# A change to a kernel

A Trainium2 kernel in raw Bass. Each change is traced through the code before it is run; then its result is given, and at the end why.

## The inputs

From the reference program:

~~~python
D_MODEL = 1024
BATCH = 1
SEQ = 256
DEPTH = 1
DEC_BATCH = 8
DEC_SEQ = 1
PAST_LEN = 2048
PAGE_SIZE = 128
GDN_HEADS = 8
GDN_DK = 128
GDN_DV = 128
QK_DIM = GDN_HEADS * GDN_DK
V_DIM = GDN_HEADS * GDN_DV
QKV_CH = 2 * QK_DIM + V_DIM
SHORT_CONV = 4
CHUNK = 64
CONF_CH = D_MODEL // 2
CONF_K = 31
N_EXPERTS = 32
TOP_K = 4
D_FF = D_MODEL
SWIGLU_LIMIT = 7.0
SWIGLU_ALPHA = 1.702
PLE_DIM = 256
NORM_EPS = 1e-6
LN_EPS = 1e-5
OFF_Q = 0
OFF_K = OFF_Q + QK_DIM
OFF_V = OFF_K + QK_DIM
OFF_Z = OFF_V + V_DIM
OFF_BETA = OFF_Z + V_DIM
OFF_A = OFF_BETA + GDN_HEADS
OFF_GLU = OFF_A + GDN_HEADS
OFF_GATE = OFF_GLU + 2 * CONF_CH
IN_COLS = OFF_GATE + 2 * D_MODEL
kernel_name = "hybrid_gdn_conformer_moe_step"
~~~

The reference program's inputs, by name, type and shape:

~~~text
x_prompt: float32 [1, 256, 1024]
x_sample: float32 [8, 1, 1024]
p_prompt: float32 [1, 1, 256, 256]
p_sample: float32 [1, 8, 1, 256]
state_gdn: float32 [1, 8, 8, 128, 128]
state_qkv_conv: float32 [1, 8, 3, 3072]
state_conf_conv: float32 [1, 8, 30, 512]
norm_mix: float32 [1, 1024]
w_in: float32 [1, 1024, 7184]
conv_qkv_w: float32 [1, 4, 3072]
a_log: float32 [1, 8]
dt_bias: float32 [1, 8]
gdn_norm: float32 [1, 128]
w_gdn_out: float32 [1, 1024, 1024]
conf_dw_w: float32 [1, 31, 512]
conf_dw_b: float32 [1, 512]
conf_ln_g: float32 [1, 512]
conf_ln_b: float32 [1, 512]
w_conf_out: float32 [1, 512, 1024]
w_out: float32 [1, 1024, 1024]
norm_ffn: float32 [1, 1024]
w_router: float32 [1, 1024, 32]
b_router: float32 [1, 32]
w_gate_up: float32 [1, 32, 1024, 2048]
b_gate_up: float32 [1, 32, 2048]
w_down: float32 [1, 32, 1024, 1024]
b_down: float32 [1, 32, 1024]
norm_ple: float32 [1, 1024]
w_ple_gate: float32 [1, 1024, 1024]
w_ple_proj: float32 [1, 256, 1024]
norm_final: float32 [1024]
~~~

## The kernel

This version passes the check below. Parts that the changes do not touch are left out, as marked.

~~~python
import concourse.bass as bass
from concourse import mybir
from contextlib import ExitStack
FP32 = mybir.dt.float32
FP32R = mybir.dt.float32r
INT32 = mybir.dt.int32
ALU = mybir.AluOpType
ACT = mybir.ActivationFunctionType
AX = mybir.AxisListType
P = 128
D = 1024
KD = D // P
TP, TS = 256, 8
T = TP + TS
H = 8
HIST = 3
CC = 512
CB = CC // P
CK = 31
QKV = 3 * D
OFF_Z, OFF_BETA, OFF_A, OFF_GLU, OFF_GATE = 3072, 4096, 4104, 4112, 5136
NE, TOPK = 32, 4
PLE = 256
NORM_EPS, LN_EPS = 1e-6, 1e-5
LIMIT, ALPHA = 7.0, 1.702
PARAM_DMAS, ROW_DMAS = 13, 6
CONSTS = 3
CAP = 64
SLOTS = 2 * CAP
PASSES = -(-T // CAP)
NO_RANKS = PASSES * CAP
MOST = T + CAP // 2
TB = 88
NTB = T // TB
CHUNK = 128
LEVELS = [2, 4, 8, 16, 32]
BIG = 3.0e38
FAR = 10000.0
CHUNK_COLS = 2048
RING = 12
RING_A = 3
WORK_SLOTS = 6
EXPERTS_EARLY = 32
CHUNKS = 12
PAIR_ROUNDS = 2 * CHUNKS // RING
SCATTER_BANKS = [4, 5, 6, 7, 2, 3, 6, 7]
EVEN = [(0, CAP), (1, CAP)]
FULL_CAP, SLIM_CAP = 96, 32
UNEVEN = [(0, FULL_CAP), (1, SLIM_CAP)]
TILES = {id(EVEN): [(0, 0, 64), (1, 64, 128)], id(UNEVEN): [(0, 0, 32), (0, 32, 64), (0, 64, 96), (1, 96, 128)]}
GROUPS = NE // 2
FREE = 4
UNEVEN_GROUPS = [5, 10]
FULL_AT = [2 * w for w in UNEVEN_GROUPS]
SLIM_AT = [2 * w + 1 for w in UNEVEN_GROUPS]
def kind_of(n):
    return UNEVEN if n in UNEVEN_GROUPS else EVEN
def runs(*also):
    cuts = sorted({0, 1, GROUPS - 1, GROUPS} | {w + i for w in UNEVEN_GROUPS for i in (0, 1)} | set(also))
    return [(lo, hi, kind_of(lo)) for lo, hi in zip(cuts, cuts[1:])]
QKV_ORDER = [(kind, 2 * g + j) for g in range(4) for kind in range(3) for j in range(2)]
PAIR_ORDER = ["qkv", "qkv", "qkv", "qkv", "qkv", "val", "sig", "qkv", "val", "sig",
              "qkv", "qkv", "z", "qkv", "z", "qkv", "z", "qkv", "z", "qkv",
              "ga", "gb", "ga", "gb", "ga", "gb", "ga", "gb"]
def _column_blocks():
    starts = {"val": OFF_GLU, "sig": OFF_GLU + CC, "z": OFF_Z, "ga": OFF_GATE, "gb": OFF_GATE + D}
    out, count = [], {}
    for what in PAIR_ORDER:
        for _ in range(2):
            i = count.get(what, 0)
            count[what] = i + 1
            if what == "qkv":
                kind, h = QKV_ORDER[i]
                out.append((what, i, kind * D + h * P))
            else:
                out.append((what, i, starts[what] + P * i))
    return out
BLOCKS = _column_blocks()
N_BLOCKS = len(BLOCKS)
BLOCK_OF = {(what, i): n for n, (what, i, _) in enumerate(BLOCKS)}
def proj_of(what, i):
    return f"proj{BLOCK_OF[(what, i)]}"
GDN_STARTS = [28, 61, 94, 127]
GDN_PLAN = [["nsq"], [], ["norm"], ["nexp", "bcast"], ["decay"], ["nrm"], [], ["mask"], ["scores"], ["tokens"], ["t1"],
            ["ad0"], ["dm0"], ["tr0", "skq0"], ["ad1"], ["dm1"], ["tr1", "srow0"], ["ad2"], ["dm2"], ["tr2", "kv0"],
            ["ad3"], ["dm3"], ["tr3", "skq1", "store0"], ["ad4"], ["dm4"], ["tr4", "srow1"], ["adl"], ["lt", "kv1"],
            ["vn0"], ["s1"], ["ks", "store1"], ["vn1"], ["s2", "o"], [], ["osq"], ["onorm"], ["oexp"], ["ofin"]]
GDN_JOBS = {"norm": ["n0", "n1", "n2", "n3"], "bcast": ["bcg0", "bcb0", "bcg1", "bcb1"],
            "scores": ["AT", "QK"], "tokens": ["kt", "vt"], "t1": ["T1"], "onorm": ["on0", "on1"]}
GDN_JOBS.update({x: [] for x in ("nsq", "nexp", "nrm", "decay", "mask", "store0", "store1", "osq", "oexp", "ofin")})
SAMPLE_STEPS = {f"{x}{j}": (x, j) for x in ("skq", "srow", "kv") for j in range(2)}
CONF_ROWS, TAILS, CONF_END = 22, 51, 48
CONF_STEPS = ["mean", "centre", "square", "var", "root", "scale", "affine", "sig", "silu"]
TAPS = {n: [1, 1, 1] for n in range(14, 40)}
TAPS.update({14: [0, 0, 2], 15: [2, 2, 2], 16: [2, 1, 1], 17: [2, 1, 2], 18: [2, 1, 1], 19: [2, 1, 1]})
TAPS.update({n: [2, 2, 2] for n in range(40, CONF_END)})
def _timetable():
    out = []
    for n in range(N_BLOCKS + 1):
        for third in range(3):
            out.append(("block", n, third))
            for g, start in enumerate(GDN_STARTS):
                if 0 <= 3 * n + third - start < len(GDN_PLAN):
                    out += [("gdn", g, step) for step in GDN_PLAN[3 * n + third - start]]
            if third == 1:
                if CONF_ROWS <= n < CONF_ROWS + 2:
                    out.append(("conf_rows", n - CONF_ROWS, 0))
                if TAILS <= n < TAILS + 6:
                    out.append(("tail", n - TAILS, 0))
            if 0 <= 3 * (n - CONF_END) + third < len(CONF_STEPS):
                out.append(("conf", CONF_STEPS[3 * (n - CONF_END) + third], 0))
            if n in TAPS:
                out.append(("conf_tap", n, third))
    return out
TIMETABLE = _timetable()
CONF_SLOTS = [(i[1], i[2]) for i in TIMETABLE if i[0] == "conf_tap" for _ in range(TAPS[i[1]][i[2]])]
assert len(CONF_SLOTS) >= CK * CB
SEMAPHORES = """consts x_loaded params_loaded ba_loaded late_loaded bd_loaded rows_loaded squares rstd_ready aT_ready
 act_order dve_order pool_order conv_ready silu_sig qkv_ready sample_acc sample_sig u_ready z_sig
 gates_in b_high bias_ready e1_ready sp_in ln_ready expa gT_ready esc_in esc_ready gcF_ready nsq nrstd nrm dec_diff
 dec_exp kb_ready kbg_ready DT0_ready osq_ready orstd_ready onorm_ready kq_ready sample_ready
 state_loaded0 state_loaded1 svn_ready os_ready sscaled state_stored0 state_stored1 sfin_stored
 masks_ready conf_done csq crstd caff csig cv_ready mix tail_stored nmax wexp gates
 selected rank inverse_norms inverse_ostd flag_ready xg_ready bd_filled bd_added outs x3 order_ready rank_moved""".split()
EXPERT_SEMAPHORES = """onehot gated selector gather_filled x_ready gate_in gate_sig hid ht_filled h_ready
 y_ready sc_filled sc_added pt_filled spread chunk_used dve_e pass_go""".split()
class Teller:
    def __init__(self, engine, sems, own):
        self.engine, self.sems, self.own = engine, sems, own
        self.count = {}
    def __call__(self, instruction, name=None):
        name = name or self.own
        self.count[name] = self.count.get(name, 0) + 1
        instruction.then_inc(self.sems[name], 1)
        self.engine.wait_ge(self.sems[name], self.count[name])
def build(nc, a, out):
    with ExitStack() as ctx:
        def sbuf(name, shape, dt=FP32):
            return ctx.enter_context(nc.sbuf_tensor(name, shape, dt))
        s = {n: ctx.enter_context(nc.semaphore(n)) for n in SEMAPHORES}
        first = {n: ctx.enter_context(nc.semaphore("e_" + n)) for n in EXPERT_SEMAPHORES}
        more = {n: ctx.enter_context(nc.semaphore("m_" + n)) for n in EXPERT_SEMAPHORES}
        loaded = [ctx.enter_context(nc.semaphore(f"slot_loaded_{i}")) for i in range(RING)]
        more_loaded = [ctx.enter_context(nc.semaphore(f"slot_loaded_more_{i}")) for i in range(RING)]
        filled = [ctx.enter_context(nc.semaphore(f"bank_filled_{i}")) for i in range(8)]
        drained = [ctx.enter_context(nc.semaphore(f"bank_drained_{i}")) for i in range(8)]
        def with_split_view(name, cols, split_name, shape):
            t = sbuf(name, [P, cols])
            at = nc.sbuf_base - 4 * cols
            return t, nc.alloc_sbuf_tensor_at(split_name, shape, FP32R, offset=at, align_bytes=32)
        ring = sbuf("ring", [P, RING, CHUNK_COLS])
        upper = ring[:, WORK_SLOTS:RING, :].rearrange("p s c -> p (s c)")
        def carve(base, start, *shape):
            n = 1
            for x in shape:
                n *= x
            v = base[:, start:start + n]
            if len(shape) == 2:
                v = v.rearrange("p (a b) -> p a b", a=shape[0])
            elif len(shape) == 3:
                v = v.rearrange("p (a b c) -> p a b c", a=shape[0], b=shape[1])
            return v
        qkvT = carve(upper, 0, 24, T)
        at = 24 * T
        lent_slots = ring[:, RING_A:WORK_SLOTS, :].rearrange("p s c -> p (s c)")
        def work_space(base, at):
            four = [carve(base, at + 512 * i, 4, P) for i in range(8)]
            kb, kbg, qg = (carve(base, at + 4096 + 528 * i, 2, T) for i in range(3))
            S1 = carve(base, at + 4096 + 1584, 2, P)
            nsq = carve(base, at + 4096, 4, T)
            nstd = carve(base, at, 4, T)
            return four + [kb, kbg, qg, S1, nsq, nstd]
# ... lines 173 to 188 left out
        CONF = CB * 286 + CB * 248
        lent, moe = with_split_view("lent", CONF + CB * T + 24 * (TS * HIST + 11) + KD * T, "moe", [P, 2 * D])
        conf = carve(lent, 0, CONF)
        cv = carve(lent, CONF, CB, T)
        hist = carve(lent, CONF + CB * T, 24, TS * HIST)
        tail = carve(lent, CONF + CB * T + 24 * TS * HIST, 24, 11)
        aT = carve(lent, CONF + CB * T + 24 * (TS * HIST + 11), KD, T)
        bias = moe[0:2 * NE, 0:2 * D]
        x_slots = carve(lent, 2 * D, KD, SLOTS)
        hT = carve(lent, 2 * D + KD * SLOTS, KD, SLOTS)
        up = carve(conf, 0, CB, 286)
        us = carve(conf, CB * 286, CB, TS, CK)
        conf_sq = carve(conf, 0, CB, T)
        pieces = carve(outputs, H * T, 5, T)
        raw = pieces[:, 0, :]
        acc = pieces[:, 1, :]
        sig = pieces[:, 2, :]
        xg = oT
        lq, sq_sum, sq_last = pieces[:, 0, :], pieces[:, 1, :], pieces[:, 2, :]
        sq = [pieces[:, 3, :], pieces[:, 4, :]]
        b_down = carve(outputs, H * T, D)[0:NE]
        vals = [pieces[:, 3, :], pieces[:, 4, :]]
        acc_odd = sbuf("acc_odd", [P, TP])
        accs = [acc[:, 0:TP], acc_odd[:]]
        sacc = sbuf("sacc", [P, 6, TS])
        stmp = sbuf("stmp", [P, 6, TS])
        par = sbuf("par", [P, 45])
        wconv = sbuf("wconv", [P, 4, 24])
        wdw = sbuf("wdw", [P, CK, CB])
        ident = sbuf("ident", [P, P])
        ones = sbuf("ones", [P, P])
        causal = sbuf("causal", [P, P])
        neg_first = sbuf("neg_first", [P, P])
        neg_mask = sbuf("neg_mask", [P, len(LEVELS) + 1, P])
        sel8 = sbuf("sel8", [H, H, P])
        eye4 = sbuf("eye4", [P, NE])
        eye2 = eye4[0:2 * NE, :]
        eye_order = sbuf("eye_order", [2 * NE, NE])
        order = sbuf("order", [1, NE], INT32)
        expert_of = sbuf("expert_of", [TB, 1])
        selector = sbuf("selector", [2 * NE, SLOTS], FP32R)
        rows8 = sbuf("rows8", [H, 2, T])
        betaT, gcF = rows8[:, 0, :], rows8[:, 1, :]
        gT, tmp8, tmp8b = acc[0:H], vals[0][0:H], vals[1][0:H]
        small8 = sbuf("small8", [H, 4])
        gbt = sbuf("gbt", [P, 4, H])
# ... lines 235 to 246 left out
        sfin = sbuf("sfin", [P, 2, P])
        qrow = sbuf("qrow", [CK - 1, 4 * P])
        pT = sbuf("pT", [P, 2, T])
        wr = sbuf("wr", [P, KD, NE])
# ... lines 251 to 255 left out
        at = [0]
        def small(*shape):
            v = carve(slots, at[0], *shape)
            n = 1
            for x in shape:
                n *= x
            at[0] += n + n % 2
            return v
# ... lines 264 to 267 left out
        ROWS = 2 * NTB + 2
# ... lines 269 to 277 left out
        before = small(TB)[0:TB]
# ... lines 279 to 283 left out
        bank = [ctx.enter_context(nc.psum_tensor(f"bank{i}", [P, 512], FP32)) for i in range(8)]
# ... lines 285 to 287 left out
        def plan(name, b):
            uses[name] = (b, count[b])
            count[b] += 1
# ... lines 291 to 294 left out
        for kind, n, x in TIMETABLE:
# ... lines 296 to 336 left out
        def to_fill(pe, name):
            b, k = uses[name]
            if k:
                pe.wait_ge(drained[b], k)
            return bank[b][:]
        def fill_done(name, instruction):
            instruction.then_inc(filled[uses[name][0]], 1)
        def to_drain(engine, name):
            b, k = uses[name]
            engine.wait_ge(filled[b], k + 1)
            return bank[b][:]
        def drain_sem(name):
            return drained[uses[name][0]]
        def wait_drained(engine, name):
            b, k = uses[name]
            engine.wait_ge(drained[b], k + 1)
        w_in = a["w_in"][0]
        def cols(w, c0, n=256):
            return w[:, c0:c0 + n].rearrange("(k p) c -> p k c", p=P)
# ... lines 356 to 358 left out
        for n, (kind, i) in enumerate(stream):
            first_use[(kind, i)] = n
        slot_fills = [len(range(i, len(stream), RING_A)) for i in range(RING_A)] + [0] * (RING - RING_A)
        def chunk_view(kind, slot):
            v = ring[:, slot, :]
            k = {"in": KD, "gdn": KD, "out": KD, "conf": CB, "down": 2}[kind]
            return v.rearrange("p (k c) -> p k c", k=k)
        def take_chunk(pe, kind, i):
            n = first_use[(kind, i)]
            pe.wait_ge(loaded[n % RING_A], 16 * (n // RING_A + 1))
            return chunk_view(kind, n % RING_A)
        def wait_used(engine, n):
            kind, i = stream[n]
            if kind == "in":
                name = f"proj{2 * n + 1}"
            else:
                name = {"conf": f"bb{4 * i + 3}", "gdn": f"ba{2 * i + 1}", "out": f"wo{2 * i + 1}"}[kind]
            to_drain(engine, name)
        def slot_of(c):
            c = c % RING
            return RING_A + c if c < RING - RING_A else (len(stream) + c - (RING - RING_A)) % RING_A
        def wait_chunk_used(sp, sm, at, c):
            sp.wait_ge(sm["chunk_used"], at * RING + (c + 1))
        block = ctx.enter_context(nc.Block())
        @block.sync
        def _(sp):
# ... lines 385 to 387 left out
            def load_chunk(e, c, slot, sems):
                if c < KD:
                    dst, src = ring[:, slot, :], w_gu[e, c * P:(c + 1) * P, :]
                else:
                    r = 2 * P * (c - KD)
                    dst = ring[:, slot, :].rearrange("p (k d) -> p k d", k=2)
                    src = w_dn[e, r:r + 2 * P, :].rearrange("(p k) d -> p k d", k=2)
                sp.dma_start(dst, src).then_inc(sems[slot], 16)
            def expert_at(pos):
                return sp.value_load(order[0:1, bass.ds(pos, 1)], min_val=0, max_val=NE - 1)
            def load_group(pos, at, sems, sm, skip_wait, first_chunk=0, known=False):
                experts = [pos, pos + 1] if known else [expert_at(pos), expert_at(pos + 1)]
                for i in range(first_chunk, 2 * CHUNKS):
                    if i >= RING or not skip_wait:
                        wait_chunk_used(sp, sm, at, i - RING)
                    load_chunk(experts[i % 2], i // 2, slot_of(i), sems)
# ... lines 404 to 425 left out
            for c in range(RING - RING_A, RING):
                wait_used(sp, len(stream) - RING + c)
                load_chunk(c % 2, c // 2, slot_of(c), loaded)
            load_group(0, 0, loaded, first, True, RING, known=True)
# ... lines 430 to 453 left out
        def q_of(g, j):
            return qkvT[:, 6 * g + j, :]
        def k_of(g, j):
            return qkvT[:, 6 * g + 2 + j, :]
        def v_of(g, j):
            return qkvT[:, 6 * g + 4 + j, :]
        def chunk(v, c):
            return v[:, c * CHUNK:(c + 1) * CHUNK]
        @block.tensor
        def _(pe):
# ... lines 464 to 478 left out
            def sum_squares(name, n):
                x = aT if n == 1 else zT
                b = to_fill(pe, name)
                for k in range(KD):
                    pe.wait_ge(s["squares"], KD * (n - 1) + k + 1 + (n > 1))
                    last = mm(b[:, 0:T], ones[:], x[:, k, :], start=k == 0, stop=k == KD - 1)
                fill_done(name, last)
            def wait_block(n, k):
                pe.wait_ge(s["aT_ready"], KD * (n - 1) + k + 1)
            sum_squares("rms1", 1)
            pe.wait_ge(s["rows_loaded"], 16 * ROW_DMAS)
            R = TS * HIST
# ... lines 491 to 533 left out
            def products4(name, lhs, rhs):
                b = to_fill(pe, name)
                for i in range(4):
                    last = mm(b[:, i * P:(i + 1) * P], lhs(i), rhs(i), start=True, stop=True)
                fill_done(name, last)
            def transposes4(name, src):
                b = to_fill(pe, name)
                for i in range(4):
                    last = tr(b[:, i * P:(i + 1) * P], src(i), ident[:])
                fill_done(name, last)
            def gdn_step(g, step):
                def name(x):
                    return f"{x}.{g}"
# ... lines 547 to 588 left out
                elif step == "lt":
                    wait_drained(pe, name("adl"))
                    wait_drained(pe, name(f"tr{len(LEVELS) - 1}"))
                    products4(name("lt"), lambda i: M[:, i, :], lambda i: DT[:, i, :])
                elif step in ("vn0", "vn1"):
# ... lines 594 to 651 left out
            for kind, n, x in TIMETABLE:
# ... lines 653 to 666 left out
                elif kind == "conf_rows":
                    pe.wait_ge(s["u_ready"], 8)
                    bb = to_fill(pe, f"crow{n}")
                    for i in range(CB):
                        if n == 0:
                            last = tr(bb[0:30, i * P:(i + 1) * P], up[:, i, 256:286], ident[:])
                        else:
                            last = tr(bb[0:TS, i * P:(i + 1) * P], us[:, i, :, CK - 1], ident[:])
                    fill_done(f"crow{n}", last)
                elif kind == "tail":
                    wait_drained(pe, proj_of("qkv", 22))
                    wait_drained(pe, proj_of("qkv", 23))
                    bb = to_fill(pe, f"tail{n}")
                    for i in range(4):
                        m = QKV_ORDER.index(divmod(4 * n + i, H))
                        last = tr(bb[0:11, i * P:(i + 1) * P], tail[:, m, :], ident[:])
                    fill_done(f"tail{n}", last)
                elif kind == "conf" and n == "mean":
                    pe.wait_ge(s["conf_done"], 1)
                    bb = to_fill(pe, "cmu")
                    for i in range(CB):
                        last = mm(bb[:, 0:T], ones[:], cv[:, i, :], start=i == 0, stop=i == CB - 1)
                    fill_done("cmu", last)
                elif kind == "conf" and n == "var":
                    pe.wait_ge(s["csq"], 1)
                    bb = to_fill(pe, "cvar")
                    for i in range(CB):
                        last = mm(bb[:, 0:T], ones[:], conf_sq[:, i, :], start=i == 0, stop=i == CB - 1)
                    fill_done("cvar", last)
            def dense(name, kind, per, n_k, rhs):
                for i in range(KD):
                    w = take_chunk(pe, kind, i // per)
                    b = to_fill(pe, f"{name}{i}")
                    o = P * (i % per)
                    for k in range(n_k):
                        last = mm(b[:, 0:T], w[:, k, o:o + P], rhs(k), start=k == 0, stop=k == n_k - 1)
                    fill_done(f"{name}{i}", last)
            pe.wait_ge(s["cv_ready"], 1)
            dense("bb", "conf", 4, CB, lambda k: cv[:, k, :])
            pe.wait_ge(s["onorm_ready"], 5)
            dense("ba", "gdn", 2, H, lambda k: oT[:, k, :])
            pe.wait_ge(s["mix"], KD)
            def tokens_of(k):
                pe.wait_ge(s["xg_ready"], k + 1)
                for j in range(NTB):
                    name = f"hm{2 * j + k // 4}"
                    b = to_fill(pe, name) if k % 4 == 0 else bank[uses[name][0]][:]
                    x = tr(b[0:TB, (k % 4) * P:(k % 4 + 1) * P], xg[:, k, j * TB:(j + 1) * TB], ident[:])
                    if k % 4 == 3:
                        fill_done(name, x)
            def keep_warm(b, n):
                for _ in range(n):
                    mm(b[:, 0:T], ones[:], xg[:, 0, :], start=True, stop=True)
            def raw_logits(b, k):
                q = slice(NE * (k % 4), NE * (k % 4 + 1))
                return mm(b[q, 0:T], wr[:, k, :], xg[:, k, :], start=k < 4, stop=k >= 4)
# ... lines 723 to 764 left out
            def gather(sm, n):
                pe.wait_ge(sm["onehot"], n + 1)
                for h in range(2):
                    for i in range(4):
                        k = 4 * h + i
                        for j in range(NTB):
                            last = mm(aux[h][:, i * SLOTS:(i + 1) * SLOTS], hm_tok[0:TB, j, k * P:(k + 1) * P],
                                      onehot[:, j, :], start=j == 0, stop=j == NTB - 1)
                    last.then_inc(sm["gather_filled"], 1)
            def wait_loaded(sems, prefilled, at, i):
                slot = slot_of(i)
                pe.wait_ge(sems[slot], at * 16 + 16 * (i // RING + 1 + prefilled[slot]))
            def down_bias(i):
                if i >= 2:
                    pe.wait_ge(s["bd_added"], i - 1)
                mm(aux[i % 2][:, 0:T], b_down[:, i * P:(i + 1) * P], gatesT[:],
                   start=True, stop=True).then_inc(s["bd_filled"], 1)
# ... lines 782 to 841 left out
            def gated_by_slot(sm, n, first):
                pe.wait_ge(sm["gated"], n + 1)
                if not first:
                    pe.wait_ge(sm["sc_added"], n * KD - KD + 5)
                for j in range(NTB):
                    last = tr(bank[2][0:SLOTS, j * TB:(j + 1) * TB], gated[:, j, :], ident[0:TB, 0:TB])
                last.then_inc(sm["pt_filled"], 1)
            def scatter(sm, n, i0, i1):
                for i in range(i0, i1):
                    mm(bank[SCATTER_BANKS[i]][:, 0:T], y[:, i * P:(i + 1) * P], spread,
                       start=True, stop=True).then_inc(sm["sc_filled"], 1)
            def last_scatter(sm, end):
                pe.wait_ge(sm["y_ready"], end * 2)
                pe.wait_ge(sm["spread"], end)
                pe.wait_ge(sm["sc_added"], (end - 1) * KD)
                scatter(sm, end - 1, 0, 6)
                pe.wait_ge(sm["sc_added"], (end - 1) * KD + 4)
                scatter(sm, end - 1, 6, 8)
# ... lines 860 to 914 left out
        def _(act):
            tell = Teller(act, s, "act_order")
            A = nc.scalar.activation
            def out_of(instruction, name):
                instruction.then_inc(drain_sem(name), 1)
                wait_drained(act, name)
            def load(dst, src, name):
                act.dma_start(dst, src).then_inc(s[name], 16)
# ... lines 923 to 946 left out
            act.dma_start(out[6][0, :, 0:HIST - 1, :], a["state_qkv_conv"][0, :, 1:HIST, :]).then_inc(s["outs"], 16)
            act.dma_start(out[7][0, :, 0:CK - 2, :], a["state_conf_conv"][0, :, 1:CK - 1, :]).then_inc(s["outs"], 16)
            out_of(nc.scalar.copy(par[:], to_drain(act, "par0")[:, 0:45]), "par0")
            b = to_drain(act, "par1")
# ... lines 951 to 960 left out
            def squares(dst, wait):
                for k in range(KD):
                    wait(k)
                    A(dst[:, k, :], xT[:, k, :], ACT.Square).then_inc(s["squares"], 1)
            def root(dst, name, scale, e=0):
                act.wait_ge(s["consts"], CONSTS)
                b = to_drain(act, name)
                out_of(A(dst, b[:, 0:T], ACT.Sqrt, bias=eps[:, e:e + 1], scale=scale), name)
            def log(dst, name, scale):
                b = to_drain(act, name)
                out_of(A(dst, b[:, 0:T], ACT.Ln, bias=eps[:, 0:1], scale=scale), name)
# ... lines 972 to 987 left out
            def gdn_step(g, step):
                def name(x):
                    return f"{x}.{g}"
                AT, Dm, DT, M, QKT, kd, vb, dec, kb, kbg, qg, S1, nsq, nstd = work[g % 2]
                vn, osq = M, kb
                if g and step in ("nsq", "decay"):
                    j = 0 if step == "nsq" else 1
                    act.wait_ge(s[f"state_stored{j}"], 16 * g)
                    load(st[:, j, :, :], state_in[2 * g + j], f"state_loaded{j}")
                if step == "norm":
                    for i in range(4):
                        log(nstd[:, i, :], name(f"n{i}"), 1.0)
                elif step == "nexp":
                    tell(A(nstd[:], nstd[:], ACT.Exp, scale=-0.5), "inverse_norms")
                elif step == "onorm":
                    for j in range(2):
                        log(ostd[:, j, :], name(f"on{j}"), 1.0 / P)
                elif step == "oexp":
                    tell(A(ostd[:], ostd[:], ACT.Exp, scale=-0.5), "inverse_ostd")
                elif step == "decay":
                    if g:
                        act.wait_ge(s["sscaled"], 2 * g)
                        act.wait_ge(s["os_ready"], 2 * g)
                        act.wait_ge(s["kbg_ready"], 2 * g)
                    for j in range(2):
                        b = to_drain(act, name(f"bcg{j}"))
                        act.wait_ge(s["dec_diff"], 4 * g + 2 * j + 2)
                        out_of(A(eg[:, j, :], b[:, 0:T], ACT.Exp), name(f"bcg{j}"))
                    tell(A(dec[:], dec[:], ACT.Exp), "dec_exp")
                elif step == "tokens":
                    for job, dst, col in (("kt", kd, esc[:, 0:2, :]), ("vt", vb, gbt[:, 2:4, :])):
                        b = to_drain(act, name(job))
                        for i in range(4):
                            h = 2 * g + i // 2
                            x = A(dst[:, i, :], b[:, i * P:(i + 1) * P], ACT.Copy, scale=col[:, i % 2, h:h + 1])
                            if i == 3:
                                out_of(x, name(job))
                elif step == "t1":
                    out_of(nc.scalar.copy(Dm[:].rearrange("p i c -> p (i c)"), to_drain(act, name("T1"))), name("T1"))
                elif step[:2] == "tr":
                    out_of(nc.scalar.copy(DT[:].rearrange("p i c -> p (i c)"), to_drain(act, name(step))), name(step))
                elif step in ("vn0", "vn1"):
                    c = int(step[2])
                    b = to_drain(act, name(step))
                    out_of(nc.scalar.copy(vn[:, c:4:2, :], b[:, 0:2 * P].rearrange("p (j v) -> p j v", j=2)), name(step))
                elif step == "s1":
                    b = to_drain(act, name(step))
                    out_of(nc.scalar.copy(S1[:], b[:, 0:2 * P].rearrange("p (j v) -> p j v", j=2)), name(step))
                elif step == "o":
                    b = to_drain(act, name(step))
                    out_of(nc.scalar.copy(oT[:, 2 * g:2 * g + 2, 0:TP], b[:].rearrange("p (j t) -> p j t", j=2)), name(step))
                elif step == "osq":
                    wait_drained(act, name("s2"))
                    act.dma_start(out[2][0, 0, 2 * g:2 * g + 2].rearrange("j k v -> k j v"), sfin[:]).then_inc(s["sfin_stored"], 16)
                elif step in ("store0", "store1"):
                    j = int(step[5])
                    h = 2 * g + j
                    wait_drained(act, f"kv0.{h}")
                    wait_drained(act, f"kv1.{h}")
                    act.dma_start(state_out[h], st[:, j, :, :]).then_inc(s[f"state_stored{j}"], 16)
            n_rows = 0
            for kind, n, x in TIMETABLE:
                if kind == "block" and x == 0:
# ... lines 1051 to 1063 left out
                    if what == "val":
                        if i >= 2:
                            act.wait_ge(s["u_ready"], 2 * (i - 1))
                        out_of(nc.scalar.copy(vals[i % 2], b[:, 0:T]), name)
                    elif what == "sig":
                        if i:
                            act.wait_ge(s["u_ready"], 2 * i)
                        else:
                            act.wait_ge(s["aT_ready"], KD)
# ... lines 1073 to 1086 left out
                    elif what == "z":
                        if i:
                            wait_drained(act, proj_of("z", i - 1))
                        else:
                            act.wait_ge(s["u_ready"], 8)
                        tell(A(rstd[:], b[:, 0:T], ACT.Sigmoid), "z_sig")
                    else:
# ... lines 1094 to 1097 left out
                elif kind in ("conf_rows", "tail"):
# ... lines 1099 to 1112 left out
                    else:
                        act.dma_start(out[7][0, :, CK - 2, :], qrow[0:TS, :]).then_inc(s["tail_stored"], 16)
                        n_rows += 1
                elif kind == "conf" and n == "var":
# ... lines 1117 to 1124 left out
            for k in range(KD):
                wait_drained(act, f"wo{k}")
                A(xg[:, k, :], xT[:, k, :], ACT.Copy, scale=par[:, 8 + k:9 + k]).then_inc(s["xg_ready"], 1)
                if k == 1:
                    act.wait_ge(s["bd_loaded"], 16 * 2)
# ... lines 1130 to 1145 left out
            def four(v, h):
                return v[:, 4 * h:4 * h + 4, :].rearrange("p k c -> p (k c)")
            def gathered(sm, n):
                for h in range(2):
                    act.wait_ge(sm["gather_filled"], n * 2 + h + 1)
                    nc.scalar.copy(four(x_slots, h), aux[h][:]).then_inc(sm["x_ready"], 1)
            def outputs_of(sm, n, used):
                act.wait_ge(sm["chunk_used"], used)
                for h in range(2):
                    nc.scalar.copy(y[:, 512 * h:512 * (h + 1)], bank[4 + h][:]).then_inc(sm["y_ready"], 1)
            def group(sm, n, used, first, last_one):
                if not first:
                    outputs_of(sm, n - 1, used)
                for h in range(2):
                    act.wait_ge(sm["gate_in"], n * 2 + h + 1)
                    A(gsig[:, 512 * h:512 * (h + 1)], gbuf[:, 512 * h:512 * (h + 1)], ACT.Sigmoid,
                      scale=ALPHA).then_inc(sm["gate_sig"], 1)
                if not last_one:
                    gathered(sm, n + 1)
                for h in range(2):
                    act.wait_ge(sm["ht_filled"], n * 2 + h + 1)
                    nc.scalar.copy(four(hT, h), bank[h][:]).then_inc(sm["h_ready"], 1)
# ... lines 1168 to 1210 left out
        def _(dve):
            v = nc.vector
            tell = Teller(dve, s, "dve_order")
            def out_of(instruction, name):
                instruction.then_inc(drain_sem(name), 1)
                wait_drained(dve, name)
# ... lines 1217 to 1220 left out
            def norm(name, gain):
                wait_drained(dve, name)
                tell(v.reciprocal(rstd[:], rstd[:]))
                for k in range(KD):
                    i = v.scalar_tensor_tensor(aT[:, k, :], xT[:, k, :], par[:, gain + k:gain + k + 1], rstd[:], ALU.mult, ALU.mult)
                    i.then_inc(s["aT_ready"], 1)
            wait_drained(dve, "par0")
            norm("rms1", 0)
            for i in range(2):
# ... lines 1230 to 1256 left out
            def four(x):
                return x[:].rearrange("p i c -> p (i c)")
            def bank4(b):
                return b[:].rearrange("p (i c) -> p i c", i=4)
            def each4(x):
                return x.unsqueeze(1).broadcast_to([P, 4, P])
            def gdn_step(g, step):
                def name(x):
                    return f"{x}.{g}"
# ... lines 1266 to 1331 left out
            def sample_step(g, step, j):
                h = 2 * g + j
                if step == "skq":
# ... lines 1335 to 1343 left out
                    tell(v.tensor_tensor(sv[:, 3, :], sv[:, 3, :], sv[:, 2, :], ALU.mult))
                    tell(v.tensor_tensor(oT[:, h, TP:T], sv[:, 1, :], sv[:, 3, :], ALU.add), "os_ready")
                elif step == "srow":
                    b = to_drain(dve, f"srow.{h}")
                    tell(v.tensor_copy(krow[:], b[0:TS, 0:P]))
                    out_of(v.tensor_tensor(vbd[:], b[0:TS, P:2 * P].unsqueeze(1).broadcast_to([TS, TS, P]),
                                           ident[0:TS, 0:TS].unsqueeze(2).broadcast_to([TS, TS, P]), ALU.mult), f"srow.{h}")
                else:
                    dve.wait_ge(s["sscaled"], h + 1)
                    for i in range(2):
                        b = to_drain(dve, f"kv{i}.{h}")
                        x = st[:, j, 4 * i:4 * i + 4, :]
                        out_of(v.tensor_tensor(x, x, b[:].rearrange("p (i v) -> p i v", i=4), ALU.add), f"kv{i}.{h}")
            def conv_taps(i, first_tap, end):
                wait_drained(dve, proj_of("qkv", i))
                x = accs[i % 2]
                for t in range(first_tap, end):
                    tell(v.scalar_tensor_tensor(x, raw[:, t:t + TP], wconv[:, t, i:i + 1], x, ALU.mult, ALU.add),
                         "conv_ready" if t == HIST - 1 else None)
            def sample_conv(g):
                b = slice(6 * g, 6 * g + 6)
                hh = hist[:, b, :].rearrange("p m (b t) -> p m b t", t=HIST)
                def w(t):
                    return wconv[:, t, b].unsqueeze(2).broadcast_to([P, 6, TS])
                tell(v.tensor_tensor(sacc[:], hh[:, :, :, 0], w(0), ALU.mult))
                for t in range(1, 4):
                    src = hh[:, :, :, t] if t < 3 else tail[:, b, HIST:11]
                    tell(v.tensor_tensor(stmp[:], src, w(t), ALU.mult))
                    tell(v.tensor_tensor(sacc[:], sacc[:], stmp[:], ALU.add), "sample_acc" if t == 3 else None)
            def conf_taps(first_tap, n):
                for t in range(first_tap, min(first_tap + n, CK * CB)):
                    i, tap = divmod(t, CK)
                    x, w = cv[:, i, 0:TP], wdw[:, tap, i:i + 1]
                    if tap == 0:
                        tell(v.tensor_scalar(x, up[:, i, 0:TP], w, par[:, 32 + i:33 + i], ALU.mult, ALU.add))
                        p = vals[0][:, 0:TS * CK].rearrange("p (b t) -> p b t", b=TS)
                        tell(v.tensor_tensor(p, us[:, i, :, :], wdw[:, :, i].unsqueeze(1).broadcast_to([P, TS, CK]), ALU.mult))
                        tell(v.tensor_reduce(cv[:, i, TP:T], p, AX.X, ALU.add))
                        tell(v.tensor_scalar(cv[:, i, TP:T], cv[:, i, TP:T], par[:, 32 + i:33 + i], None, ALU.add))
                    else:
                        tell(v.scalar_tensor_tensor(x, up[:, i, tap:tap + TP], w, x, ALU.mult, ALU.add),
                             "conf_done" if t == CK * CB - 1 else None)
            def over_blocks(x):
                return x.unsqueeze(1).broadcast_to([P, CB, T])
            for kind, n, x in TIMETABLE:
                if kind == "block" and n:
                    what, i, _ = BLOCKS[n - 1]
                    before, j = BLOCKS[n - 2][:2] if n >= 2 else (None, 0)
                    earlier, m = BLOCKS[n - 3][:2] if n >= 3 else (None, 0)
                    name = f"proj{n - 1}"
                    if x == 0 and what == "sig":
                        wait_drained(dve, name)
                        wait_drained(dve, proj_of("val", i))
                        if i == 0:
                            dve.wait_ge(s["consts"], CONSTS)
                        tell(v.tensor_tensor(up[:, i, 30:286], vals[i % 2][:, 0:TP], rstd[:, 0:TP], ALU.mult), "u_ready")
                        tell(v.tensor_tensor(us[:, i, :, CK - 1], vals[i % 2][:, TP:T], rstd[:, TP:T], ALU.mult), "u_ready")
                    elif x == 0 and what == "z":
                        dve.wait_ge(s["z_sig"], i + 1)
# ... lines 1403 to 1409 left out
                    if x >= 1 and what == "qkv":
                        if i == 0 and x == 1:
                            wait_drained(dve, "par1")
                            wait_drained(dve, "par2")
                        conv_taps(i, *((0, 2) if x == 1 else (2, 3)))
                    if x == 2 and before == "qkv" and j % 6 == 5:
                        sample_conv(j // 6)
                elif kind == "gdn":
                    gdn_step(n, x)
                elif kind == "conf_tap" and (n, x) in CONF_SLOTS:
                    conf_taps(CONF_SLOTS.index((n, x)), CONF_SLOTS.count((n, x)))
                elif kind == "conf":
                    if n == "mean":
                        b = to_drain(dve, "cmu")
                        out_of(v.tensor_scalar(vals[0], b[:, 0:T], 1.0 / CC, None, ALU.mult), "cmu")
                    elif n == "centre":
                        tell(v.tensor_tensor(cv[:], cv[:], over_blocks(vals[0]), ALU.subtract))
# ... lines 1427 to 1492 left out
            PER = 4
            def half(x, h):
                return x[:, 512 * h:512 * (h + 1)]
            def sides(kind, pos):
                at = 0
                for x, cap in kind:
                    yield pos + x, slice(at, at + cap), cap
                    at += cap
            def make_selector(sm, eye, kind, pos):
                for at, side, cap in sides(kind, pos):
                    x = v.tensor_copy(selector[:, side], eye[:, bass.ds(at, 1)].broadcast_to([2 * NE, cap]))
                x.then_inc(sm["selector"], 1)
            def make_onehot(sm, n, kind, pos, low=0):
                for at, side, cap in sides(kind, pos):
                    x = v.tensor_tensor(onehot[:, :, side],
                                        iota[:, bass.ds(low, cap)].unsqueeze(1).broadcast_to([TB, NTB, cap]),
                                        rank[:, :, bass.ds(at, 1)].broadcast_to([TB, NTB, cap]), ALU.is_equal)
                x.then_inc(sm["onehot"], 1)
                dve.wait_ge(sm["onehot"], n + 1)
            def make_gated(sm, kind, pos):
                for at, side, cap in sides(kind, pos):
                    x = v.tensor_tensor(gated[:, :, side], onehot[:, :, side],
                                        gates[:, :, bass.ds(at, 1)].broadcast_to([TB, NTB, cap]), ALU.mult)
                x.then_inc(sm["gated"], 1)
            def group(sm, n, pos, kind, after, low, first, last_one, end=False):
                at = n * PAIR_ROUNDS
                own = [0]
                def then(x, wait=True):
                    own[0] += 1
                    x.then_inc(sm["dve_e"], 1)
                    if wait:
                        dve.wait_ge(sm["dve_e"], n * PER + own[0])
# ... lines 1525 to 1533 left out
                if end:
                    dve.wait_ge(sm["sc_added"], n * KD - KD)
                    for i in range(KD):
                        dve.wait_ge(s["bd_filled"], i + 1)
                        v.tensor_tensor(xT[:, i, :], xT[:, i, :], bank[6 + i % 2][:, 0:T], ALU.add).then_inc(s["bd_added"], 1)
                    dve.wait_ge(s["bd_added"], KD)
                dve.wait_ge(sm["chunk_used"], at * RING + 2 * KD)
                for h in range(2):
                    v.tensor_scalar(half(gbuf, h), bank[h][:], LIMIT, None, ALU.min).then_inc(sm["gate_in"], 1)
                for h in range(2):
                    then(v.tensor_scalar(half(ubuf, h), bank[2 + h][:], LIMIT, -LIMIT, ALU.min, ALU.max), h == 1)
# ... lines 1545 to 1554 left out
            def add_back(sm, n, i0, i1):
                for i in range(i0, i1):
                    dve.wait_ge(sm["sc_filled"], n * KD + (i + 1))
                    v.tensor_tensor(xT[:, i, :], xT[:, i, :], bank[SCATTER_BANKS[i]][:, 0:T], ALU.add).then_inc(sm["sc_added"], 1)
            make_onehot(first, 0, EVEN, 0)
            make_selector(first, eye2, EVEN, 0)
# ... lines 1561 to 1569 left out
            def each_row(x):
                return x[:, FREE:].unsqueeze(1).broadcast_to([TB, ROWS, left])
# ... lines 1572 to 1603 left out
            with dve.If(most > CAP):
                dve.wait_ge(first["sc_added"], GROUPS * KD)
                for i, pos in enumerate(FULL_AT):
                    ranks = rank[:, :, pos:pos + 1]
                    in_full, below = moved[:, 0:NTB, i:i + 1], moved[:, NTB:2 * NTB, i:i + 1]
                    v.tensor_scalar(in_full, ranks, FAR + CAP, FAR, ALU.is_ge, ALU.mult).then_inc(s["rank_moved"], 1)
                    v.tensor_scalar(below, ranks, FAR + FULL_CAP, None, ALU.is_lt).then_inc(s["rank_moved"], 1)
                    dve.wait_ge(s["rank_moved"], 4 * i + 2)
                    v.tensor_tensor(in_full, in_full, below, ALU.mult).then_inc(s["rank_moved"], 1)
                    dve.wait_ge(s["rank_moved"], 4 * i + 3)
                    v.tensor_tensor(ranks, ranks, in_full, ALU.add).then_inc(s["rank_moved"], 1)
                    dve.wait_ge(s["rank_moved"], 4 * i + 4)
                for i, pos in enumerate(SLIM_AT):
                    ranks = rank[:, :, pos:pos + 1]
                    v.tensor_scalar(ranks, ranks, float(CAP - SLIM_CAP), None, ALU.add).then_inc(s["rank_moved"], 1)
                    dve.wait_ge(s["rank_moved"], 4 * len(FULL_AT) + i + 1)
                dve.sem_inc(more["pass_go"], 1)
                with dve.Fori(1, PASSES) as j:
# ... lines 1622 to 1641 left out
        def _(pool):
# ... lines 1643 to 1660 left out
            tell(g_.affine_select(out=x, in_=x, compare_op=ALU.not_equal, fill=-1.0, base=0,
                                  pattern=[[-2, P // 2]], channel_multiplier=1))
            tell(g_.memset(neg_mask[:], 0.0))
            for lv, side in enumerate(LEVELS + [P // 2]):
                n = P // (2 * side)
                x = neg_mask[:, lv, :].rearrange("p (a b i) -> p a b i", a=n, b=2)[:, :, 0, :]
                tell(g_.memset(x, -1.0))
                tell(g_.affine_select(out=x, in_=x, compare_op=ALU.is_ge, fill=0.0, base=-side,
                                      pattern=[[-2 * side, n], [0, side]], channel_multiplier=1))
                tell(g_.affine_select(out=x, in_=x, compare_op=ALU.is_ge, fill=0.0, base=2 * side - 1,
                                      pattern=[[2 * side, n], [0, side]], channel_multiplier=-1),
                     "masks_ready" if lv == len(LEVELS) else None)
            def gdn_step(g, step):
                AT, Dm, DT, M, QKT, kd, vb, dec, kb, kbg, qg, S1, nsq, nstd = work[g % 2]
                vn, osq = M, kb
                qk4 = qkvT[:, 6 * g:6 * g + 4, :]
                if step == "nsq":
                    pool.wait_ge(s["qkv_ready"], 6 * (g + 1))
                    pool.wait_ge(s["sample_ready"], g + 1)
                    if g >= 2:
                        wait_drained(pool, f"o.{g - 2}")
                        wait_drained(pool, f"s2.{g - 2}")
                        for j in range(2):
                            to_drain(pool, f"on{j}.{g - 2}")
                    tell(g_.tensor_tensor(nsq[:], qk4, qk4, ALU.mult), "nsq")
                elif step == "nrm":
                    pool.wait_ge(s["kb_ready"], 2 * (g + 1))
                    for j in range(2):
                        wait_drained(pool, f"bcg{j}.{g}")
                    tell(g_.tensor_tensor(kbg[:], kb[:], eg[:], ALU.mult), "kbg_ready")
                    tell(g_.tensor_tensor(qg[:], qkvT[:, 6 * g:6 * g + 2, :], eg[:], ALU.mult), "kbg_ready")
                elif step == "osq":
                    wait_drained(pool, f"o.{g}")
                    pool.wait_ge(s["os_ready"], 2 * (g + 1))
                    o2 = oT[:, 2 * g:2 * g + 2, :]
                    tell(g_.tensor_tensor(osq[:], o2, o2, ALU.mult), "osq_ready")
                if SAMPLE_STEPS.get(step, ("", 0))[0] == "skq":
                    j = SAMPLE_STEPS[step][1]
                    to_drain(pool, f"skq.{2 * g + j}")
                    x = st[:, j, :, :]
                    tell(g_.tensor_tensor(x, x, eg[:, j, TP:T].unsqueeze(2).broadcast_to([P, TS, P]), ALU.mult), "sscaled")
            for kind, n, x in TIMETABLE:
                if kind == "gdn":
                    gdn_step(n, x)
            for j in range(2):
                pool.wait_ge(s[f"state_stored{j}"], 16 * 4)
            tell(g_.iota(iota_int[:, 0:NE], pattern=[[1, NE]], base=0, channel_multiplier=0))
            tell(g_.tensor_copy(expert_row, iota_int[:, 0:NE]))
            tell(g_.iota(iota_int, pattern=[[1, NO_RANKS + CAP]], base=int(FAR), channel_multiplier=0))
            tell(g_.tensor_copy(iota, iota_int))
            for i in range(2):
                r = slice(NE * i, NE * (i + 1))
                tell(g_.iota(iota_int[r, 0:1], pattern=[[0, 1]], base=0, channel_multiplier=1))
                tell(g_.tensor_copy(expert_of[r, :], iota_int[r, 0:1]), "consts" if i else None)
            tell(g_.affine_select(out=before, in_=ones[0:TB, 0:TB], compare_op=ALU.is_ge, fill=0.0, base=-1,
                                  pattern=[[1, TB]], channel_multiplier=-1), "consts")
_INS = ["x_prompt", "x_sample", "p_prompt", "p_sample", "state_gdn", "state_qkv_conv", "state_conf_conv",
        "norm_mix", "w_in", "conv_qkv_w", "a_log", "dt_bias", "gdn_norm", "w_gdn_out", "conf_dw_w", "conf_dw_b",
        "conf_ln_g", "conf_ln_b", "w_conf_out", "w_out", "norm_ffn", "w_router", "b_router", "w_gate_up", "b_gate_up",
        "w_down", "b_down", "norm_ple", "w_ple_gate", "w_ple_proj", "norm_final"]
_OUTS = [(1, TP, D), (TS, 1, D), (1, 1, H, P, P), (1, 1, HIST, QKV), (1, 1, CK - 1, CC),
         (1, TS, H, P, P), (1, TS, HIST, QKV), (1, TS, CK - 1, CC)]
def kernel(**inputs):
    import numpy as np
# ... lines 1725 to 1728 left out
    for name in _INS:
        x = np.ascontiguousarray(inputs[name])
        arrays["in_" + name] = x
        aps[name] = nc.dram_tensor("in_" + name, x.shape, FP32, kind="ExternalInput").ap()
    for i, shape in enumerate(_OUTS):
        outs.append(nc.dram_tensor(f"out_{i}", shape, FP32, kind="ExternalOutput").ap())
    build(nc, aps, outs)
    r = run(nc, [arrays], core_ids=[0])
    return tuple(r.results[0][f"out_{i}"] for i in range(len(_OUTS)))
~~~

## The check

Each version is built for the chip and then run in the instruction-level simulator with its race detector on. The run must end, and the outputs must be finite and agree with the reference within bounds. A version can fail by a data race, a semaphore race, a deadlock, NaN or inf, wrong values, a read of memory that it has not written, or a refusal by the build. The simulator fills memory that was never written with NaN and refuses most reads of bytes that still belong to an earlier tile. The race detector takes semaphore waits and drains, with what follows from them, as order. Queue order serves between TensorE's matmuls and transposes, except in the row-tile case below; on another engine it does not order a compute instruction's write after an earlier compute instruction's read, whatever the distance. It also counts as data races, when nothing orders them, two engines on one PSUM bank and 32-partition quadrant, reads included; two matmuls from different row tiles of one tiling mode into one bank and quadrant; and two Pool instructions in which different Q7 cores both read or both write the same 16 partitions, the cores being counted from each operand's start partition. A wait on an engine's compute instruction covers its earlier compute instructions. Most reads of SBUF or PSUM bytes last written under another tensor's name are refused, padding included.

## Change 1, to the kernel above

~~~diff
--- before.py
+++ after.py
@@ -91,9 +91,9 @@
 SAMPLE_STEPS = {f"{x}{j}": (x, j) for x in ("skq", "srow", "kv") for j in range(2)}
 CONF_ROWS, TAILS, CONF_END = 22, 51, 48
 CONF_STEPS = ["mean", "centre", "square", "var", "root", "scale", "affine", "sig", "silu"]
-TAPS = {n: [1, 1, 1] for n in range(14, 40)}
-TAPS.update({14: [0, 0, 2], 15: [2, 2, 2], 16: [2, 1, 1], 17: [2, 1, 2], 18: [2, 1, 1], 19: [2, 1, 1]})
-TAPS.update({n: [2, 2, 2] for n in range(40, CONF_END)})
+TAPS = {n: [1, 0, 1] for n in range(14, CONF_END)}
+POOL_TAPS = range(21, 42)
+DVE_BLOCKS = 2
 def _timetable():
     out = []
     for n in range(N_BLOCKS + 1):
@@ -111,10 +111,13 @@
                 out.append(("conf", CONF_STEPS[3 * (n - CONF_END) + third], 0))
             if n in TAPS:
                 out.append(("conf_tap", n, third))
+            if n in POOL_TAPS:
+                out.append(("pool_tap", n, third))
     return out
 TIMETABLE = _timetable()
 CONF_SLOTS = [(i[1], i[2]) for i in TIMETABLE if i[0] == "conf_tap" for _ in range(TAPS[i[1]][i[2]])]
-assert len(CONF_SLOTS) >= CK * CB
+assert len(CONF_SLOTS) >= CK * DVE_BLOCKS + CB - DVE_BLOCKS
+assert 3 * len(POOL_TAPS) >= CK * (CB - DVE_BLOCKS)
 SEMAPHORES = """consts x_loaded params_loaded ba_loaded late_loaded bd_loaded rows_loaded squares rstd_ready aT_ready
  act_order dve_order pool_order conv_ready silu_sig qkv_ready sample_acc sample_sig u_ready z_sig
  gates_in b_high bias_ready e1_ready sp_in ln_ready expa gT_ready esc_in esc_ready gcF_ready nsq nrstd nrm dec_diff
@@ -210,6 +213,7 @@
         vals = [pieces[:, 3, :], pieces[:, 4, :]]
         acc_odd = sbuf("acc_odd", [P, TP])
         accs = [acc[:, 0:TP], acc_odd[:]]
+        pool_tap = sbuf("pool_tap", [P, TP])
         sacc = sbuf("sacc", [P, 6, TS])
         stmp = sbuf("stmp", [P, 6, TS])
         par = sbuf("par", [P, 45])
@@ -682,7 +686,7 @@
                         last = tr(bb[0:11, i * P:(i + 1) * P], tail[:, m, :], ident[:])
                     fill_done(f"tail{n}", last)
                 elif kind == "conf" and n == "mean":
-                    pe.wait_ge(s["conf_done"], 1)
+                    pe.wait_ge(s["conf_done"], 2)
                     bb = to_fill(pe, "cmu")
                     for i in range(CB):
                         last = mm(bb[:, 0:T], ones[:], cv[:, i, :], start=i == 0, stop=i == CB - 1)
@@ -1370,19 +1374,24 @@
                     src = hh[:, :, :, t] if t < 3 else tail[:, b, HIST:11]
                     tell(v.tensor_tensor(stmp[:], src, w(t), ALU.mult))
                     tell(v.tensor_tensor(sacc[:], sacc[:], stmp[:], ALU.add), "sample_acc" if t == 3 else None)
-            def conf_taps(first_tap, n):
-                for t in range(first_tap, min(first_tap + n, CK * CB)):
+            def sample_taps(i):
+                p = vals[0][:, 0:TS * CK].rearrange("p (b t) -> p b t", b=TS)
+                tell(v.tensor_tensor(p, us[:, i, :, :], wdw[:, :, i].unsqueeze(1).broadcast_to([P, TS, CK]), ALU.mult))
+                tell(v.tensor_reduce(cv[:, i, TP:T], p, AX.X, ALU.add))
+                tell(v.tensor_scalar(cv[:, i, TP:T], cv[:, i, TP:T], par[:, 32 + i:33 + i], None, ALU.add),
+                     "conf_done" if i == CB - 1 else None)
+            def conf_taps(at, n):
+                for t in range(at, min(at + n, CK * DVE_BLOCKS + CB - DVE_BLOCKS)):
+                    if t >= CK * DVE_BLOCKS:
+                        sample_taps(DVE_BLOCKS + t - CK * DVE_BLOCKS)
+                        continue
                     i, tap = divmod(t, CK)
                     x, w = cv[:, i, 0:TP], wdw[:, tap, i:i + 1]
                     if tap == 0:
                         tell(v.tensor_scalar(x, up[:, i, 0:TP], w, par[:, 32 + i:33 + i], ALU.mult, ALU.add))
-                        p = vals[0][:, 0:TS * CK].rearrange("p (b t) -> p b t", b=TS)
-                        tell(v.tensor_tensor(p, us[:, i, :, :], wdw[:, :, i].unsqueeze(1).broadcast_to([P, TS, CK]), ALU.mult))
-                        tell(v.tensor_reduce(cv[:, i, TP:T], p, AX.X, ALU.add))
-                        tell(v.tensor_scalar(cv[:, i, TP:T], cv[:, i, TP:T], par[:, 32 + i:33 + i], None, ALU.add))
+                        sample_taps(i)
                     else:
-                        tell(v.scalar_tensor_tensor(x, up[:, i, tap:tap + TP], w, x, ALU.mult, ALU.add),
-                             "conf_done" if t == CK * CB - 1 else None)
+                        tell(v.scalar_tensor_tensor(x, up[:, i, tap:tap + TP], w, x, ALU.mult, ALU.add))
             def over_blocks(x):
                 return x.unsqueeze(1).broadcast_to([P, CB, T])
             for kind, n, x in TIMETABLE:
@@ -1699,9 +1708,27 @@
                     to_drain(pool, f"skq.{2 * g + j}")
                     x = st[:, j, :, :]
                     tell(g_.tensor_tensor(x, x, eg[:, j, TP:T].unsqueeze(2).broadcast_to([P, TS, P]), ALU.mult), "sscaled")
+            def conf_tap(at):
+                i, tap = divmod(at, CK)
+                i += DVE_BLOCKS
+                x, w = cv[:, i, 0:TP], wdw[:, tap, i:i + 1].broadcast_to([P, TP])
+                if tap == 0:
+                    tell(g_.tensor_tensor(x, up[:, i, 0:TP], w, ALU.mult))
+                    tell(g_.tensor_tensor(x, x, par[:, 32 + i:33 + i].broadcast_to([P, TP]), ALU.add))
+                else:
+                    tell(g_.tensor_tensor(pool_tap[:], up[:, i, tap:tap + TP], w, ALU.mult))
+                    tell(g_.tensor_tensor(x, x, pool_tap[:], ALU.add), "conf_done" if at == CK * (CB - DVE_BLOCKS) - 1 else None)
             for kind, n, x in TIMETABLE:
                 if kind == "gdn":
                     gdn_step(n, x)
+                elif kind == "pool_tap":
+                    at = 3 * (n - POOL_TAPS[0]) + x
+                    if at == 0:
+                        wait_drained(pool, "par0")
+                        wait_drained(pool, "par2")
+                        pool.wait_ge(s["u_ready"], 2 * CB)
+                    if at < CK * (CB - DVE_BLOCKS):
+                        conf_tap(at)
             for j in range(2):
                 pool.wait_ge(s[f"state_stored{j}"], 16 * 4)
             tell(g_.iota(iota_int[:, 0:NE], pattern=[[1, NE]], base=0, channel_multiplier=0))
~~~

### Trace

1. Hunks, in order.
 - `TAPS` becomes `[1, 0, 1]` for blocks 14 to 47. `POOL_TAPS = range(21, 42)` and `DVE_BLOCKS = 2` are new.
 - `_timetable` gains `("pool_tap", n, third)`, and two asserts are restated.
 - `pool_tap` is a new `[P, TP]` fp32 SBUF tensor.
 - The PE wait on `conf_done` goes from 1 to 2.
 - DVE: `sample_taps` is split out. `conf_taps` handles `cv[:, 0:2, 0:TP]` and all four sample columns `cv[:, i, TP:T]`.
 - Pool: `conf_tap` produces `cv[:, 2:4, 0:TP]`. It waits on `par0`, `par2` and `u_ready`, and increments `conf_done`.

2. Slot counts. There are 34 blocks of 2 slots, so 68, and 31*2 + 2 = 64 are needed. Slot 0 is (14,0), slot 31 is (29,2), slot 62 is (45,0) and slot 63 is (45,2). Slots 64 to 67 give an empty range. On Pool, 3*21 = 63 and 62 are needed: `at` = 0 at (21,0), 31 at (31,1), 61 at (41,1). All four blocks get 31 prompt taps. Blocks 0 and 1 get their sample columns at tap 0, blocks 2 and 3 through t = 62 and 63. Coverage is complete.

3. Values. At tap 0 Pool forms `up*w` and then adds `par[:, 32 + i:33 + i]`, which matches the DVE `tensor_scalar` with mult and add. Later taps form `pool_tap = up*w` and `x += pool_tap`. `i += DVE_BLOCKS` makes i 2 or 3. Any extra rounding is of fp32 size. No value is lost.

4. Pool operands. All are SBUF fp32. `[P, 1].broadcast_to([P, TP])` is the form of `eye[:, bass.ds(at, 1)].broadcast_to(...)`, and Pool already takes a step-0 operand with `eg`. The Trainium skill's SBUF page takes partitions from dim 0 only, and all these operands keep a plain dim 0. `pool_tap` is written whole before its first read. It costs 1,024 bytes per partition; the total cannot be formed because allocations are left out.

5. Order inside Pool. The GPSIMD page warns that consecutive Pool instructions are no barrier between cores. Every new instruction goes through `tell`, which waits on an own-engine count. At `at` = 1, the product is waited for before the add, and the add before the next product overwrites `pool_tap`. All start at partition 0, so each core keeps its own 16 partitions. The last instruction uses `conf_done` instead and is taken up in step 9.

6. Inputs of Pool's first tap. `up[:, i, 30:286]` is written by DVE with two `u_ready` counts per "sig" block. The "sig" blocks are 12, 13, 18 and 19, handled at n = 13, 14, 19, 20. The total is 8 and `pool.wait_ge(s["u_ready"], 2 * CB)` needs 8. `par` is covered by `par0`. `wdw` comes from the later parameter banks. ACT drains `par1` in program order through `out_of`, so the `par2` wait should cover it too; the copies themselves are left out. For the head `up[:, i, 0:30]`, a DVE writer is covered by `u_ready` and a Pool writer by `tell`; that line is left out.

7. Does the Pool wait for `u_ready` 8 close a cycle? It sits at tick 63, and DVE gives the eighth count at tick 60. Pool work at ticks up to 62 is issued ahead of the wait. DVE at tick 60 has no printed dependence on Pool work after tick 63. PE's `mean` is at tick 144, after Pool's tick 124 and DVE's tick 137. No cycle appears.

8. `vals[0]` as scratch `p`. The first use moves from (14,2) to (14,0). "val" 0 was consumed at n = 13. ACT writes `vals[0]` again for block 16 after `u_ready` >= 2, which alone would not order it after `p`. Could they meet? Blocks 14 and 15 are "qkv" and share `raw`; reusing it should need DVE's taps for block 14, at n = 15. Those follow `p` at either slot, so an earlier `p` is only safer; the exact ACT waits are left out. The uses at (29,2), (45,0) and (45,2) follow "val" 2's consumption at n = 19, and `vals[0]` is rewritten only by DVE's `mean`. The move is harmless on the printed lines.

9. `conf_done` has two incrementing engines. `Teller` makes DVE wait `conf_done >= 1` after its increment, and Pool likewise. Can different increments meet those waits? If the two were unordered, yes, and that would be a semaphore race. The ticks decide.
 - Pool's increment is at (41,1), tick 124, and its own wait follows.
 - Pool's "osq" for g = 2 is plan index 34, tick 94 + 34 = 128. Its "nsq" for g = 3 is tick 127. Both come after that wait on Pool's queue.
 - DVE's increment is at (45,2), tick 137.
 - "ofin" for g = 2 is index 37, tick 131. ACT's and Pool's printed `gdn_step` have no "ofin", and PE writes no SBUF, so it falls to DVE. It needs `ostd`, which ACT makes at "onorm" and "oexp" from PE sums of Pool's `osq`.
 - For g = 3, `kb` overlays `nsq` at offset 4096. Its maker, again not ACT or Pool, must therefore follow PE's read of Pool's `nsq`. Pool itself waits for `kb_ready` at tick 132.

10. Consequence of step 9. Pool's increment, then its wait, then `osq`/`nsq`, then PE, ACT and DVE, then DVE's increment. The first count is always Pool's. DVE's increment cannot meet Pool's wait, and PE's wait for 2 needs both. DVE's branches for "ofin" and `kb` are left out, so this order rests on the data they must consume.

11. DVE's own wait for 1 is then met early by Pool's count and does not hold for DVE's last `tensor_scalar`. Does anything need it? That instruction writes `cv[:, 3, TP:T]`. DVE next touches `cv` at "centre", after `to_drain(dve, "cmu")`, and PE fills `cmu` only after `conf_done >= 2`. Its input `cv` columns were ordered by the preceding `tell`. The weakened wait costs nothing.

12. `cv` ownership. Pool writes columns 0 to 255 of blocks 2 and 3, DVE writes 256 to 263; the bytes are disjoint. The four regions `conf`, `cv`, `hist`, `tail` are carved apart. `conf_sq`, which overlays `up` and `us`, is written after `cmu`, so after Pool's last read of `up`. PE's "conf_rows" only reads `up` and `us`.

13. Names and loops. `at` in the Pool function is a fresh local name and `small` keeps the outer list. The printed `elif` chains on PE, ACT and DVE ignore "pool_tap"; part of the planning loop is left out.

14. Weighing. No certain fault is found. The riskiest new access is the shared `conf_done`: a semaphore race would be first if DVE's tick-137 increment were unordered with Pool's. The chain from Pool's `osq` and `nsq` into DVE's "ofin" and `kb` closes it, with `pe.wait_ge(s["conf_done"], 2)` covering both halves of `cv`. The forecast is a pass, with that semaphore as the main doubt.

Verdict before the run: it passes the check (chance of passing: 70 in 100).

### Result

The version passed the check. It also gave the right result on a Trainium2 chip.

## Why change 1 passed

A near version was refused by the build:

~~~text
ValueError: I-9529: Engine Pool is invalid for TensorScalarPtr instruction. Must be DVE. A scalar_tensor_tensor runs only on the Vector engine (DVE), and the compiler refuses the program. Use nc.vector.scalar_tensor_tensor
  line 1760, in kernel: build(nc, aps, outs)
  line 1649, in build: @block.gpsimd
  line 1729, in _: conf_tap(at)
  line 1717, in conf_tap: tell(g_.scalar_tensor_tensor(x, up[:, i, tap:tap + TP], w, x, ALU.mult, ALU.add),
~~~

From that version to this one:

~~~diff
--- before.py
+++ after.py
@@ -214,4 +214,5 @@
         acc_odd = sbuf("acc_odd", [P, TP])
         accs = [acc[:, 0:TP], acc_odd[:]]
+        pool_tap = sbuf("pool_tap", [P, TP])
         sacc = sbuf("sacc", [P, 6, TS])
         stmp = sbuf("stmp", [P, 6, TS])
@@ -1711,10 +1712,11 @@
                 i, tap = divmod(at, CK)
                 i += DVE_BLOCKS
-                x, w = cv[:, i, 0:TP], wdw[:, tap, i:i + 1]
+                x, w = cv[:, i, 0:TP], wdw[:, tap, i:i + 1].broadcast_to([P, TP])
                 if tap == 0:
-                    tell(g_.tensor_scalar(x, up[:, i, 0:TP], w, par[:, 32 + i:33 + i], ALU.mult, ALU.add))
+                    tell(g_.tensor_tensor(x, up[:, i, 0:TP], w, ALU.mult))
+                    tell(g_.tensor_tensor(x, x, par[:, 32 + i:33 + i].broadcast_to([P, TP]), ALU.add))
                 else:
-                    tell(g_.scalar_tensor_tensor(x, up[:, i, tap:tap + TP], w, x, ALU.mult, ALU.add),
-                         "conf_done" if at == CK * (CB - DVE_BLOCKS) - 1 else None)
+                    tell(g_.tensor_tensor(pool_tap[:], up[:, i, tap:tap + TP], w, ALU.mult))
+                    tell(g_.tensor_tensor(x, x, pool_tap[:], ALU.add), "conf_done" if at == CK * (CB - DVE_BLOCKS) - 1 else None)
             for kind, n, x in TIMETABLE:
                 if kind == "gdn":
~~~

The convolution for the prompt columns of `cv` blocks 2 and 3 moves to the Pool engine, and it could most easily have broken on the choice of instruction. The near version issued `g_.scalar_tensor_tensor(x, up[:, i, tap:tap + TP], w, x, ALU.mult, ALU.add)`, and the build refused it: "Engine Pool is invalid for TensorScalarPtr instruction. Must be DVE." That rule comes from the message.

The passing version splits each tap into two `g_.tensor_tensor` calls: from tap 1 on, a product into `pool_tap`, then `tell(g_.tensor_tensor(x, x, pool_tap[:], ALU.add), ...)`; tap 0 forms its product in `x` and adds the bias from `par`. The per-partition weight becomes a tensor operand through `.broadcast_to([P, TP])`. The near version's tap-0 `g_.tensor_scalar` was replaced too; that call is issued first, at tap 0, and the traceback names only the later one, so the message does not show `tensor_scalar` refused; whether a later step of the build would refuse it is not shown.

The split adds a scratch buffer, and `tell` waits for each product before its add and for each add before the next product. The code also keeps the join right: `pe.wait_ge(s["conf_done"], 2)` needs both Pool's and DVE's increments before PE sums all four blocks of `cv`.

The trace in hindsight. Step 4 decided it: the new Pool operands are legal, with `tensor_tensor` on SBUF fp32 and a broadcast weight. It checked operand form, though not that the fused instruction is refused on Pool, which the message adds. Step 5 closed the reuse of `pool_tap`. The slot counts recount: 68 against 64, 63 against 62, with Pool's last tap at tick 124 and DVE's last at 137. Two details are false, and neither touches the verdict. Step 12 says that `conf_sq` overlays `up` and `us`, but it takes 4*264 = 1,056 columns and `us` starts at 4*286 = 1,144, so it overlays `up` alone. Step 1 says that two asserts are restated, but one is restated and one is new. Steps 6, 8, 9 and 10 rested partly on left-out lines (`par2` draining, ACT waits, the makers of `kb` and "ofin"). The pass settles, for the simulator's detector, the doubt over two engines incrementing `conf_done`; which left-out line orders them is likely the chain given.

To carry over. When elementwise work moves from the Vector engine to Pool, check that each instruction exists there: `scalar_tensor_tensor` is refused, while `tensor_tensor` with a broadcast weight and a waited-on scratch tile is accepted.
